# A change to a kernel

A Trainium2 kernel in raw Bass. Each change is traced through the code before it is run; then its result is given, and at the end why.

## The inputs

From the reference program:

~~~python
D_MODEL = 1024
BATCH = 1
SEQ = 256
DEPTH = 2
CHUNK = 64
SB_BLOCK = 128
EPS = 1e-6
GLA_HEADS = 4
GLA_HEAD_K = 64
GLA_HEAD_V = 128
GLA_DK = GLA_HEADS * GLA_HEAD_K
GLA_DV = GLA_HEADS * GLA_HEAD_V
GLA_GATE_RANK = 16
GLA_GATE_NORMALIZER = 16.0
SB_HEADS = 8
SB_HEAD_DIM = 64
SB_D = SB_HEADS * SB_HEAD_DIM
MIX_WIDTH = GLA_DV + SB_D
IN_WIDTH = 2 * GLA_DK + 2 * GLA_DV + GLA_GATE_RANK + 3 * SB_D
CONV_WIDTH = 31
D_FF = -(-8 * D_MODEL // (3 * 256)) * 256
N_EVEN = (DEPTH + 1) // 2
N_ODD = DEPTH // 2
DEPTH_2 = 1
RET_HEADS = 4
RET_QK_DIM = 256
RET_V_DIM = 256
RET_QK = RET_HEADS * RET_QK_DIM
RET_V = RET_HEADS * RET_V_DIM
POOL_WINDOWS = (2, 4, 8, 16)
POOL_GROUPS = 4
POOL_GROUP_DIM = 256
POOL_WIDTH = POOL_GROUPS * POOL_GROUP_DIM
N_BRANCH = 2
IN_WIDTH_2 = 2 * RET_QK + 2 * RET_V + POOL_WIDTH + N_BRANCH * D_MODEL
D_FF_2 = 2816
ROPE_BASE = 10000.0
NORM_EPS = 1e-6
FFN_RES_WEIGHT = 0.5
_drawn_inputs = setup_inputs
def setup_inputs(seed=0):
    out = dict(first_inputs(seed))
    for name, value in second_inputs(seed + 1).items():
        if name != "x":
            out[name + "_2"] = value
    return out
def setup_inputs(seed=0):
    import zlib
    import numpy as np
    out = dict(_drawn_inputs(seed))
    spreads = {}
    factors = {'hy_sb_q_norm': 4.607,
     'hy_sb_k_norm': 5.044,
     'cv_b_pw1': 5.343,
     'cv_ln_b': 5.667,
     'cv_b_pw2': 3.514,
     'norm_ffn1_2': 8.0,
     'norm_mix_2': 5.706,
     'gate_bias_2': 8.0,
     'pool_scale_2': 25.351,
     'norm_ffn2_2': 29.088,
     'norm_final_2': 8.269}
    for name, (base, spread) in spreads.items():
        noise = np.random.default_rng([zlib.crc32(name.encode()), seed]).standard_normal(out[name].shape)
        drawn = base * np.exp(spread * noise) if base else spread * noise
        out[name] = __import__('jax').numpy.asarray(drawn.astype(out[name].dtype))
    for name, factor in factors.items():
        out[name] = (out[name] * factor).astype(out[name].dtype)
    return out
~~~

## The kernel

This version passes the check below. Parts that the changes do not touch are left out, as marked.

~~~python
from contextlib import ExitStack
import concourse.bass as bass
from concourse import mybir
P = 128
D = 1024
T = 256
FC = 11
FAST = 8
UC = 2048
R = 4
S = 4
F32 = mybir.dt.float32
# ... lines 13 to 16 left out
EPS = 1e-6
NK = {"ident": 0, "later": 128, "ones": 256, "mask": 384, "rest": 640, "blk": 768}
NKW = 770
PAR = {"mix0": 0, "ffn0": 8, "mix1": 16, "ffn1": 24, "n1": 32, "nm": 40, "n2": 48, "gla": 56, "gq": 57, "gk": 58,
       "ln_g": 59, "ln_b": 67, "pool": 75}
PARW = 83
UNITS = {"sq": 2, "sk": 2, "sv": 2, "gqk": 2, "gv": 2, "gr": 2, "hout": 4, "ff0": 33, "pw1": 8, "pw2": 4, "ff1": 33,
         "ffa": 33, "p": 4, "pw": 1, "gp": 8, "q": 4, "k": 4, "v": 4, "gret": 4, "gu": 8, "out2": 4, "ffb": 33}
class Signals:
# ... lines 26 to 35 left out
    def up(self, name, *key, by=1):
        n = self.made[name] = self.made.get(name, 0) + by
        if key:
            assert self.counting or self.value[name, key] == n
            self.value[name, key] = n
        return self.sem(name), by
    def at(self, name, *key):
        name, key = self.same.get((name, key), (name, key))
        if self.counting:
            return self.sem(name), self.value.get((name, key), 1)
        return self.sem(name), self.value[name, key]
    def last(self, name):
        return self.sem(name), self.made[name]
    def alias(self, name, key, other, other_key):
        self.same[name, key] = other, other_key
class Banks:
    def __init__(self, signals):
        self.s, self.of, self.before = signals, {}, {}
# ... lines 54 to 56 left out
    def take(self, b, *key):
        self.of[key], self.before[key] = b, self.uses[b]
        self.uses[b] += 1
        return b
# ... lines 61 to 63 left out
    def room(self, *key):
        return self.s.sem(f"empty{self.of[key]}"), self.before[key]
    def full(self, *key):
        return self.s.up(f"full{self.of[key]}", *key)
    def filled(self, *key):
        return self.s.at(f"full{self.of[key]}", *key)
    def empty(self, *key):
        name = f"empty{self.of[key]}"
        self.s.value[name, key] = self.before[key] + 1
        return self.s.sem(name), 1
    def emptied(self, *key):
        return self.s.at(f"empty{self.of[key]}", *key)
class Waits:
    def __init__(self, engine):
        self.engine, self.met = engine, {}
    def wait_ge(self, sem, value):
        if self.met.get(sem.name, 0) < value:
            self.met[sem.name] = value
            self.engine.wait_ge(sem, value)
# ... lines 83 to 87 left out
def build(nc, xin, wst, wg, wg2, cst, par, brow, cosin, rmask, pmat, dft, w_dw, b_dw, out):
    NU = wst.shape[0]
    assert NU == sum(UNITS.values())
    with ExitStack() as ctx:
        def sb(name, shape, dt=F32):
            return ctx.enter_context(nc.sbuf_tensor(name, shape, dt))
        sig = Signals(nc, ctx)
        banks = Banks(sig)
        raw = sb("raw", [P, R, UC])
        whi = sb("whi", [P, S, UC], F32R)
        wlo = sb("wlo", [P, S, UC], F32R)
        xh = sb("xh", [P, 8, T], F32R)
        xl = sb("xl", [P, 8, T], F32R)
        yh = sb("yh", [P, 8, T], F32R)
        yl = sb("yl", [P, 8, T], F32R)
        h = sb("h", [P, 2, D])
        kc = sb("kc", [P, NKW])
        pr = sb("pr", [P, PARW])
        st = sb("st", [P, 96])
        sil = sb("sil", [P, 2, T])
        hid = sb("hid", [P, 2, T])
        AR = sb("AR", [P, 14080])
# ... lines 110 to 112 left out
        ps = [ctx.enter_context(nc.psum_tensor(f"ps{i}", [P, 512], F32)) for i in range(8)]
        nhalf = sb("nhalf", [P, 16])
        sts = [sb(f"state{n}", [P, 2, 256]) for n in range(2)]
        two = sb("two", [P, 2, 256], F32R)
        sums = sb("sums", [P, 4, P])
        rstd, ss = st[:, 0:2], st[:, 2:4]
        junk = AR[:, 13056:14080]
# ... lines 120 to 137 left out
        def tcols(t):
            return slice(P * t, P * t + P)
        def halves(b):
            return ps[b][:, :].rearrange("p (k c) -> p k c", k=2)
        ident = const("ident")
        U, n = {}, 0
# ... lines 144 to 146 left out
        def lo_at(v):
            return sig.at("lo", v)
        def hi(e, q, v):
            if v < NU:
                q.wait_ge(*sig.at("raw%d" % (v % R), v))
                if v >= S:
                    q.wait_ge(*sig.at("used", v - S))
                e.copy(whi[:, v % S, :], raw[:, v % R, :]).then_inc(*sig.up("hi", v))
        def lo(e, q, v):
            if v < NU:
                q.wait_ge(*sig.at("hi", v))
                if v >= S:
                    q.wait_ge(*sig.at("used", v - S))
                e.scalar_tensor_tensor(out=wlo[:, v % S, :], in0=raw[:, v % R, :], scalar=1.0,
                                       in1=whi[:, v % S, :].bitcast(F32), op0=ALU.mult,
                                       op1=ALU.subtract).then_inc(*sig.up("lo", v))
        def piece(v, n, k):
            return v, slice(UC // n * k, UC // n * (k + 1))
        def hi_piece(e, q, v, n, k):
            q.wait_ge(*sig.at(f"raw{v}_{k}", v, k))
            s, cols = piece(v, n, k)
            e.copy(whi[:, s, cols], raw[:, s, cols]).then_inc(*sig.up("hi_piece", v, k))
        def lo_piece(e, q, v, n, k):
            s, cols = piece(v, n, k)
            q.wait_ge(*sig.at("hi_piece", v, k))
            e.tensor_tensor(wlo[:, s, cols], raw[:, s, cols], whi[:, s, cols].bitcast(F32),
                            ALU.subtract).then_inc(*sig.up("lo_piece", v, k))
            if k == n - 1:
                sig.alias("lo", (v,), "lo_piece", (v, k))
        def lo_quarter(e, q, v, k, ready="hi"):
            q.wait_ge(*sig.at(ready, v))
            if v >= S:
                q.wait_ge(*sig.at("used", v - S))
            cols = slice(UC // 4 * k, UC // 4 * k + UC // 4)
# ... lines 181 to 183 left out
        def hi_half(e, q, v, k):
# ... lines 185 to 187 left out
            if v >= S:
                q.wait_ge(*sig.at("used", v - S))
            cols = slice(UC // 2 * k, UC // 2 * k + UC // 2)
            e.copy(whi[:, v % S, cols], raw[:, v % R, cols]).then_inc(*sig.up("hi", v) if k else sig.up("hi_half", v))
        def mm3(e, o, ah, al, bh, bl, start, stop, skip=False):
            e.matmul(o, ah, bh, start=start, stop=False, skip_group_check=skip)
            e.matmul(o, ah, bl, start=False, stop=False, skip_group_check=skip)
            return e.matmul(o, al, bh, start=False, stop=stop, skip_group_check=skip)
        def mm(e, o, a, b, start=True, stop=True, skip=False):
            return e.matmul(o, a, b, start=start, stop=stop, skip_group_check=skip)
        def tr(e, o, i):
            return e.transpose(o, i, ident[0:i.shape[0], 0:i.shape[0]])
        def h_at(stage, t, half):
            if stage is None:
                return sig.at("x0%d" % half if t == 0 else "x1", 0)
            if stage == "bp2":
                return sig.at("h_bias", t, half)
            return banks.emptied("acc", stage, t, half)
        def turn_x(e, q, name, after, t, half, src=None, to="x", ready=None):
            b = banks.take_turn(to, name, t, half)
            q.wait_ge(*banks.room(to, name, t, half))
            q.wait_ge(*(ready or h_at(after, t, half)))
            src = h[:, t, :] if src is None else src
            for i in range(4):
                k = 4 * half + i
                last = tr(e, ps[b][:, 128 * i:128 * i + 128], src[:, 128 * k:128 * k + 128])
            last.then_inc(*banks.full(to, name, t, half))
        def quarter(e, q, key, u, t, j, b, lh, ll, ready):
            if j == 0:
                banks.take(b, key, t)
                q.wait_ge(*banks.room(key, t))
            q.wait_ge(*ready(t, j))
            for k in range(4):
                q.wait_ge(*(sig.at("lo_piece", u + j, k if u + j == 0 else k // 2) if u + j < 2 else lo_at(u + j)))
                kk = 4 * j + k
                s = (u + j) % S
                last = mm3(e, ps[b][:, :], lh[:, kk, tcols(t)], ll[:, kk, tcols(t)], whi[:, s, 512 * k:512 * k + 512],
                           wlo[:, s, 512 * k:512 * k + 512], kk == 0, kk == 7)
            if j == 1:
                last.then_inc(*banks.full(key, t))
                if t == 1:
                    sig.alias("used", (u + 1,), f"full{b}", (key, t))
            elif t == 1:
                last.then_inc(*sig.up("used", u))
        def x_of(name):
            return lambda t, j: banks.emptied("x", name, t, j)
        def chunk(e, q, key, u, ready, bank=(4, 5), lh=xh, ll=xl):
            for t in range(2):
                for j in range(2):
                    quarter(e, q, key, u, t, j, bank[t], lh, ll, ready)
        def out_part(e, q, stage, u, t, k0, lh, ll, acc, first=False, last=False, high=None, low=None):
            q.wait_ge(*lo_at(u))
            if first:
                for half in range(2):
                    banks.take(acc[half], "acc", stage, t, half)
                    q.wait_ge(*banks.room("acc", stage, t, half))
            parts = [(k, half, slice(1024 * k + 512 * half, 1024 * k + 512 * half + 512)) for k in range(2)
                     for half in range(2)]
            if low:
                q.wait_ge(*high)
                for k, half, c in parts:
                    mm(e, ps[acc[half]][:, :], lh[:, k0 + k, tcols(t)], whi[:, u % S, c], first and k == 0, False)
                    mm(e, ps[acc[half]][:, :], lh[:, k0 + k, tcols(t)], wlo[:, u % S, c], False, False)
                q.wait_ge(*low)
# ... lines 252 to 262 stand in the diff
                    sig.alias("used", (u,), f"full{acc[1]}", ("acc", stage, t, 1))
            elif t == 1:
                end.then_inc(*sig.up("used", u))
        ACC = ((0, 1), (2, 3))
        def norm_act(e, q, name, after, t, x_free=None):
            for half in range(2):
                norm_half_act(e, q, name, t, half, x_free)
            norm_square(e, q, name, after, t)
        def norm_half_act(e, q, name, t, half, x_free=None):
# ... lines 272 to 275 left out
            for i in range(4):
                k = 4 * half + i
                last = e.activation(xh[:, k, tcols(t)], ps[b][:, 128 * i:128 * i + 128], ACT.Copy, bias=0.0,
                                    scale=parm(name, k))
            last.then_inc(*sig.up("xh", name, t, half))
        def norm_square(e, q, name, after, t):
            for half in range(2):
                q.wait_ge(*h_at(after, t, half))
            if "sumsq" in sig.made:
                q.wait_ge(*sig.last("sumsq"))
            e.activation(junk, h[:, t, :], ACT.Square, bias=0.0, scale=1.0,
                         accum_out=ss[:, t:t + 1]).then_inc(*sig.up("sumsq", name, t))
# ... lines 288 to 296 left out
        def norm_var(e, q, name, t):
            q.wait_ge(*sig.at("sumsq", name, t))
            e.tensor_scalar(rstd[:, t:t + 1], ss[:, t:t + 1], 1.0 / D, EPS, ALU.mult,
                            ALU.add).then_inc(*sig.up("var", name, t))
# ... lines 301 to 306 left out
        def norm_pool(e, q, name, t):
            q.wait_ge(*sig.at("var", name, t))
            root(e, q, rstd[:, t:t + 1], 1, "rstd", name, t)
        def residual(e, q, stage, before, t, acc, combined=None):
            q.wait_ge(*banks.filled("acc", stage, t, 1))
            for half in range(2):
                cols = slice(512 * half, 512 * half + 512)
                q.wait_ge(*(sig.at("combined", combined, t, half) if combined else h_at(before, t, half)))
                e.tensor_tensor(h[:, t, cols], ps[acc[half]][:, :], h[:, t, cols], ALU.add).then_inc(*banks.empty("acc", stage, t, half))
        def split_turned_act(e, q, to, name, t, half, dh, gain=None, y_free=None):
            q.wait_ge(*banks.filled(to, name, t, half))
            if y_free:
                q.wait_ge(*y_free)
# ... lines 320 to 328 left out
        def split_turned_dve(e, q, to, name, t, half, dh, dl, gain=None):
# ... lines 330 to 341 left out
        FF = {"ffn0": ("ff0", 1.0, "hy", "mix1", "mix0"), "ffn1": ("ff1", 1.0, "cv", "n1", "mix1"),
# ... lines 343 to 356 left out
        def tensor_hidden(e, q, f, j):
            b = banks.take(7 if 0 < j <= FAST else 6, "hid", f, j)
            q.wait_ge(*banks.room("hid", f, j))
# ... lines 360 to 363 left out
            last.then_inc(*banks.full("hid", f, j))
        def tensor_fast(e, q, f, u, j, products):
            s = u % S
            b11, t1, b21, b22 = (slice(512 * k, 512 * k + 512) for k in range(4))
            for p in products:
# ... lines 369 to 371 left out
                if j == 0:
                    banks.take(b, "fast", f, p)
                    q.wait_ge(*banks.room("fast", f, p))
                q.wait_ge(*lo_at(u))
# ... lines 376 to 382 left out
                if j == FAST - 1:
                    last.then_inc(*banks.full("fast", f, p))
                elif p == 6:
                    last.then_inc(*sig.up("used", u))
            if j == FAST - 1 and 6 in products:
                sig.alias("used", (u,), "full6", ("fast", f, 6))
        def tensor_ffn(e, q, f):
            units, weight, before, following, _ = FF[f]
# ... lines 391 to 417 left out
            sig.alias("x_free", (f,), "full5", (f"{f}_in{FC - 1}", 1))
            u = [ff_down(u0, j) for j in range(FAST, FC)]
            for t in range(2):
                q.wait_ge(*sig.at("yl", f, FAST))
                out_part(e, q, f, u[0], t, 2 * (FAST % 4), yh, yl, ACC[t], first=True)
                if t == 0:
                    tensor_hidden(e, q, f, FC - 1)
            for n in range(1, 3):
                q.wait_ge(*sig.at("yl", f, FAST + n))
                out_part(e, q, f, u[n], 0, 2 * ((FAST + n) % 4), yh, yl, ACC[0], last=n == 2)
            out_part(e, q, f, u[1], 1, 2 * ((FAST + 1) % 4), yh, yl, ACC[1])
# ... lines 429 to 436 stand in the diff
            q.wait_ge(*sig.at("rstd", f, t))
            if j:
                q.wait_ge(*sig.at("hid", f, j - 1, t))
            e.activation(sil[:, t, :], ps[banks.of[key, t]][:, 0:256], ACT.Silu, bias=0.0,
                         scale=rstd[:, t:t + 1]).then_inc(*sig.up("sil", f, j, t))
        def scalar_hidden(e, q, f, j):
            q.wait_ge(*banks.filled("hid", f, j))
            q.wait_ge(*sig.at("used", ff_down(U[FF[f][0]], FAST - 2 if j < FAST + 2 else FAST - 1)))
            k0 = 2 * (j % 4)
            e.activation(yh[:, k0:k0 + 2, :], halves(banks.of["hid", f, j]), ACT.Copy, bias=0.0,
                         scale=1.0).then_inc(*sig.up("yh", f, j))
        def scalar_turned(e, q, f, j):
# ... lines 449 to 453 left out
            else:
                q.wait_ge(*sig.at("y_free", FF[f][4]))
            e.activation(turned, ps[banks.of["hid", f, j]][:, :].rearrange("p (k c) -> p k c", k=4), ACT.Copy, bias=0.0,
                         scale=1.0).then_inc(*banks.empty("hid", f, j))
            q.wait_ge(*banks.emptied("hid", f, j))
            if j >= 2:
                q.wait_ge(*sig.at("used", ff_down(U[FF[f][0]], j - 2)))
            else:
                q.wait_ge(*sig.at("y_free", FF[f][4]))
# ... lines 463 to 466 left out
        def scalar_mixed(e, q, f, j):
            v = ff_down(U[FF[f][0]], j)
            q.wait_ge(*sig.at("mixed", v, 3))
            q.wait_ge(*(sig.at("used", ff_down(U[FF[f][0]], j - 1)) if j else sig.at("y_free", FF[f][4])))
            e.copy(mixh, mix).then_inc(*sig.up("mixed_hi", v))
        def scalar_ffn(e, q, f):
            units, weight, before, following, _ = FF[f]
# ... lines 474 to 499 left out
            q.wait_ge(*sig.at("mixed_lo", ff_down(u0, FAST - 1)))
            e.activation(fastw[0], ps[FAST_BANK[0]][:, :], ACT.Copy, bias=0.0, scale=1.0).then_inc(*banks.empty("fast", f, 0))
# ... lines 502 to 525 left out
        def vector_gate_ffn(e, q, f, j, t):
# ... lines 527 to 529 left out
            q.wait_ge(*sig.at("rstd", f, t))
            if weight != 1.0:
                scale = st[:, 92 + t:93 + t]
                if j == 0:
                    e.tensor_scalar(scale, rstd[:, t:t + 1], weight, None, ALU.mult).then_inc(*sig.up("scale", f, t))
# ... lines 535 to 542 left out
        def vector_hidden(e, q, f, j):
            k0 = 2 * (j % 4)
# ... lines 545 to 556 left out
        def vector_mix(e, q, f, j):
# ... lines 558 to 564 left out
            else:
                q.wait_ge(*sig.at("y_free", FF[f][4]))
# ... lines 567 to 581 left out
        def vector_combine(e, q, f, steps):
            before = FF[f][2]
            c0, c1 = fastw
            def product(p):
                return ps[FAST_BANK[p]][:, :]
            def part(t, half):
                q.wait_ge(*h_at(before, t, half))
                q.wait_ge(*banks.filled("x", f, t, half))
                q.wait_ge(*sig.at("sumsq", f, t))
                return h[:, t, 512 * half:512 * half + 512]
            for step in steps:
                if step == 0:
                    q.wait_ge(*banks.filled("fast", f, 1))
                    o = part(0, 0)
                    e.tensor_tensor(o, product(1), o, ALU.add).then_inc(*banks.empty("fast", f, 1))
                if step == 1:
# ... lines 598 to 600 left out
                    e.tensor_tensor(o, o, c0, ALU.add).then_inc(*sig.up("combined", f, 0, 0))
                    q.wait_ge(*sig.at("combined", f, 0, 0))
                    q.wait_ge(*banks.filled("fast", f, 5))
                    e.tensor_tensor(c0, product(5), c0, ALU.add).then_inc(*banks.empty("fast", f, 5))
                    q.wait_ge(*banks.emptied("fast", f, 5))
                    q.wait_ge(*banks.filled("fast", f, 6))
                    e.tensor_tensor(c1, product(6), c0, ALU.add).then_inc(*banks.empty("fast", f, 6))
                if step == 2:
                    q.wait_ge(*banks.emptied("fast", f, 6))
                    q.wait_ge(*banks.filled("fast", f, 4))
                    e.tensor_tensor(c0, product(4), c0, ALU.add).then_inc(*sig.up("v"))
                    o = part(1, 0)
                    e.tensor_tensor(o, o, c1, ALU.add).then_inc(*sig.up("v"))
                    o = part(1, 1)
                    e.tensor_tensor(o, o, c1, ALU.add).then_inc(*sig.up("v"))
                    q.wait_ge(*sig.last("v"))
                    o = part(0, 1)
                    e.tensor_tensor(o, o, c0, ALU.add).then_inc(*sig.up("v"))
# ... lines 619 to 623 left out
                    e.tensor_tensor(o, product(4), o, ALU.add).then_inc(*banks.empty("fast", f, 4))
# ... lines 625 to 630 left out
        def vector_ffn(e, q, f):
            units, weight, before, following, _ = FF[f]
# ... lines 633 to 804 left out
        def scalar_gate_log(e, q):
# ... lines 806 to 810 left out
            e.activation(e1, e1, ACT.Exp, bias=0.0, scale=-1.0).then_inc(*sig.up("a"))
            q.wait_ge(*sig.last("a"))
            e.activation(e1, e1, ACT.Ln, bias=1.0, scale=1.0).then_inc(*sig.up("gate_ln", 0))
# ... lines 814 to 817 left out
        def tensor_decays(e, q):
            b = banks.take_turn("rest")
            q.wait_ge(*banks.room("rest"))
# ... lines 821 to 823 left out
            last.then_inc(*banks.full("rest"))
            b = banks.take_turn("decay")
            q.wait_ge(*banks.room("decay"))
# ... lines 827 to 830 left out
            last.then_inc(*banks.full("decay"))
        def scalar_decays(e, q):
            q.wait_ge(*banks.filled("rest"))
            q.wait_ge(*sig.at("log_a", 0))
            e.activation(e1, ps[banks.of["rest",]][:, :], ACT.Exp, bias=0.0, scale=1.0 / 16).then_inc(*banks.empty("rest"))
# ... lines 836 to 840 left out
        def tensor_z_scores(e, q, i):
# ... lines 842 to 844 left out
            q.wait_ge(*banks.room("z", i))
# ... lines 846 to 849 left out
            mm(e, ps[0][:, 256:384], kT[:, 128:256], qT[:, 128:256]).then_inc(*banks.full("z", i))
        def scalar_z_scores(e, q, i):
# ... lines 852 to 857 left out
            e.activation(w, ps[0][:, 0:384], ACT.Abs, bias=0.0, scale=1.0).then_inc(*sig.up("a"))
            q.wait_ge(*sig.last("a"))
            e.activation(w, w, ACT.Exp, bias=0.0, scale=-1.0).then_inc(*sig.up("a"))
            q.wait_ge(*sig.last("a"))
            e.activation(w, w, ACT.Ln, bias=1.0, scale=1.0).then_inc(*sig.up("z_ln", i))
# ... lines 863 to 874 left out
        def tensor_z_between(e, q, i):
            kp, bt = zbufs[i % 2][1], ps[1]
            banks.take(1, "between", i)
            q.wait_ge(*banks.room("between", i))
# ... lines 879 to 881 left out
            mm(e, bt[:, 256:384], const("later"), kp[:, 256:384], start=False, stop=True,
               skip=True).then_inc(*banks.full("between", i))
        def vector_z_between(e, q, i):
            ls, kp, w = zbufs[i % 2]
            q.wait_ge(*banks.filled("between", i))
            e.tensor_tensor(w, ls, ps[1][:, 0:384], ALU.add).then_inc(*banks.empty("between", i))
        def scalar_z_between(e, q, i):
            w = zbufs[i % 2][2]
            q.wait_ge(*banks.emptied("between", i))
            e.activation(w, w, ACT.Exp, bias=0.0, scale=1.0).then_inc(*sig.up("z_exp", i))
# ... lines 892 to 895 left out
        def tensor_z_values(e, q, i):
            w = zbufs[i % 2][2]
            bk, c0, rows = 2 + i // 4, 256 * (i // 2 % 2), slice(64 * (i % 2), 64 * (i % 2) + 64)
            if i % 4 == 0:
                banks.take(bk, "sb", i // 4)
                q.wait_ge(*banks.room("sb", i // 4))
# ... lines 902 to 906 left out
            mm(e, ps[bk][rows, c0 + 128:c0 + 256], svn[:, 1, hc], w[:, 256:384], start=False, stop=True,
               skip=True).then_inc(*(banks.full("sb", i // 4) if i % 4 == 3 else sig.up("z_read", i)))
# ... lines 909 to 917 left out
        def tensor_turn_q(e, q):
            b = banks.take_turn("gqT")
            q.wait_ge(*banks.room("gqT"))
# ... lines 921 to 926 left out
            last.then_inc(*banks.full("gqT"))
# ... lines 928 to 937 left out
        def tensor_state(e, q, n):
# ... lines 939 to 941 left out
            q.wait_ge(*banks.room("update", n))
# ... lines 943 to 947 left out
            last.then_inc(*banks.full("update", n))
        def vector_state(e, q, n):
            b = banks.of["update", n]
            q.wait_ge(*banks.filled("update", n))
            if n == 0:
                q.wait_ge(*sig.at("zeros", 1))
# ... lines 954 to 970 left out
        def tensor_queried(e, q, n):
# ... lines 972 to 974 left out
            q.wait_ge(*banks.room("queried", n))
# ... lines 976 to 979 left out
            last.then_inc(*banks.full("queried", n))
        def scalar_queried(e, q, n):
            t, c = divmod(n, 2)
            rows = slice(64 * c, 64 * c + 64)
            q.wait_ge(*banks.filled("queried", n))
            e.activation(mixn[rows, t, 0:512], ps[banks.of["queried", n]][rows, :], ACT.Copy, bias=0.0,
                         scale=1.0).then_inc(*banks.empty("queried", n))
        def vector_gla_norm(e, q, t):
# ... lines 988 to 990 left out
            s4 = st[:, 32 + 4 * t:36 + 4 * t]
# ... lines 992 to 994 left out
            e.tensor_tensor(tp, m, m, ALU.mult).then_inc(*sig.up("v"))
            q.wait_ge(*sig.last("v"))
            e.tensor_reduce(s4, tp.rearrange("p (h d) -> p h d", h=4), AXX, ALU.add).then_inc(*sig.up("v"))
            q.wait_ge(*sig.last("v"))
            e.tensor_scalar(s4, s4, 1.0 / 128, EPS, ALU.mult, ALU.add).then_inc(*sig.up("gla_var", t))
            q.wait_ge(*sig.at("gla_rstd", t))
            e.tensor_tensor(m3, m3, s4.unsqueeze(2).to_broadcast([P, 4, 128]), ALU.mult).then_inc(*sig.up("gla_normed", t))
# ... lines 1002 to 1029 stand in the diff
            quarter(e, q, "sk", u, 0, 1, 4, xh, xl, x)
            quarter(e, q, "sk", u, 1, 0, 5, xh, xl, x)
            tensor_heads(e, q, "sq", 0)
            quarter(e, q, "sk", u, 1, 1, 5, xh, xl, x)
            u = U["sv"]
            quarter(e, q, "sv", u, 0, 0, 4, xh, xl, x)
            tensor_heads(e, q, "sq", 1)
            quarter(e, q, "sv", u, 0, 1, 4, xh, xl, x)
# ... lines 1038 to 1044 left out
            u = U["gqk"]
# ... lines 1046 to 1092 left out
            u = U["hout"]
            q.wait_ge(*banks.emptied("sb", 0))
            out_part(e, q, "hy", u, 0, 4, yh, yl, HACC[0], first=True)
            tensor_z_values(e, q, 7)
            out_part(e, q, "hy", u, 1, 4, yh, yl, HACC[1], first=True)
            q.wait_ge(*banks.emptied("sb", 1))
            out_part(e, q, "hy", u + 1, 0, 6, yh, yl, HACC[0])
            turn_x(e, q, "mix", None, 0, 0, mixn[:, 0, :], "y", sig.at("gla_out", 0))
            out_part(e, q, "hy", u + 1, 1, 6, yh, yl, HACC[1])
            turn_x(e, q, "mix", None, 1, 0, mixn[:, 1, :], "y", sig.at("gla_out", 1))
            q.wait_ge(*banks.emptied("y", "mix", 0, 0))
            out_part(e, q, "hy", u + 2, 0, 0, yh, yl, HACC[0])
            out_part(e, q, "hy", u + 3, 0, 2, yh, yl, HACC[0], last=True)
            q.wait_ge(*banks.emptied("y", "mix", 1, 0))
            out_part(e, q, "hy", u + 2, 1, 0, yh, yl, HACC[1])
            turn_x(e, q, "ffn0", "hy", 0, 0)
            turn_x(e, q, "ffn0", "hy", 0, 1)
# ... lines 1110 to 1119 stand in the diff
            hi_piece(e, q, 1, 2, 1)
# ... lines 1121 to 1128 stand in the diff
            scalar_heads(e, q, "sq", 1)
            q.wait_ge(*sig.at("ld_wg", 0))
            e.copy(wgh[:, 0:128], wgr).then_inc(*sig.up("wg_hi", 0))
            e.copy(wgh[:, 128:256], wgr)
            e.copy(wgl[:, 128:256], wgr).then_inc(*sig.up("wg_pad", 0))
            q.wait_ge(*sig.at("ld_const", 0))
            hi(e, q, 5)
            scalar_heads(e, q, "sk", 0)
            hi(e, q, 6)
            scalar_heads_turned(e, q, "sq", 0)
            scalar_heads(e, q, "sk", 1)
            hi(e, q, 7)
            scalar_heads_turned(e, q, "sq", 1)
# ... lines 1142 to 1185 left out
            for t in range(2):
                q.wait_ge(*banks.emptied("gr", t))
                e.activation(srn[:, t, :], srn[:, t, :], ACT.Silu, bias=0.0, scale=1.0).then_inc(*sig.up("gr_silu", t))
            hi(e, q, 15)
            hi(e, q, 16)
            split_turned_act(e, q, "y", "mix", 0, 0, yh, parm("gla"))
            split_turned_act(e, q, "y", "mix", 1, 0, yh, parm("gla"))
            hi(e, q, 17)
# ... lines 1194 to 1202 stand in the diff
            lo_piece(e, q, 1, 2, 1)
            norm_half_dve(e, q, "mix0", 1, 0)
# ... lines 1205 to 1212 stand in the diff
            vector_heads(e, q, "sq", 1)
            q.wait_ge(*sig.at("wg_hi", 0))
            e.tensor_tensor(wgl[:, 0:128], wgr, wgh[:, 0:128].bitcast(F32), ALU.subtract).then_inc(*sig.up("wg_lo", 0))
            q.wait_ge(*sig.at("ld_const", 0))
            lo(e, q, 5)
            vector_heads(e, q, "sk", 0)
            lo(e, q, 6)
            vector_heads(e, q, "sk", 1)
# ... lines 1221 to 1278 left out
        def gpsimd_hybrid(e, q):
            for n in range(2):
                e.memset(sts[n][:, :, :], 0.0).then_inc(*sig.up("zeros", n))
# ... lines 1282 to 1338 left out
        def tensor_prepare(e, q, m):
            q.wait_ge(*sig.at("wk_lo", 0))
            q.wait_ge(*sig.at("ek_lo", 0))
            for half in range(2):
                b = banks.take(2 + half, "spec", m, half)
                q.wait_ge(*banks.room("spec", m, half))
                f0, n = MS[m]
                mm(e, ps[b][0:n, :], ek[0:96, f0:f0 + n],
                   wk[0:96, 512 * half:512 * half + 512]).then_inc(*banks.full("spec", m, half))
        def vector_glu_sum(e, q, j, t):
# ... lines 1349 to 1352 left out
            q.wait_ge(*sig.at("rstd", "mix1", t))
            e.scalar_tensor_tensor(out=glu[:, t, :], in0=ps[4 + t][:, :], scalar=rstd[:, t:t + 1],
                                   in1=bp1[:, 512 * j:512 * j + 512], op0=ALU.mult,
                                   op1=ALU.add).then_inc(*banks.empty("pw1", j, t))
# ... lines 1357 to 1364 left out
        def scalar_glu(e, q, j, t):
# ... lines 1366 to 1369 left out
            q.wait_ge(*sig.at("y_free", "ffn0"))
            e.copy(uh[:, t, 256 * j:256 * j + 256], glu[:, t, 0:256]).then_inc(*sig.up("u_hi", j, t))
        def freq_at(c, m):
            if c == 0:
                b, c0, group = (6, 7, 3)[m], 0, m
            else:
                b, c0, group = (None, (6, 7), (4, 5))[c][m // 2], 256 * (m % 2), m // 2
            return b, c0, group
        def tensor_forward(e, q, c):
            at, n = CH[c]
            for t in range(2):
                for j in range(at // 256, (at + n) // 256):
                    q.wait_ge(*sig.at("u_lo", j, t))
                for m in range(3):
                    b, c0, group = freq_at(c, m)
                    first = m == 0 or freq_at(c, m - 1)[2] != group
                    if t == 0 and first:
                        banks.take(b, "freq", c, group)
                        q.wait_ge(*banks.room("freq", c, group))
# ... lines 1389 to 1392 left out
                    if t == 1 and (m == 2 or freq_at(c, m + 1)[2] != group):
                        last.then_inc(*banks.full("freq", c, group))
# ... lines 1395 to 1421 left out
        def freq_part(c, m):
            at, n = CH[c]
            src = (prod[:, 0, 0:n], prod[:, 2, 0:n], spec[0:65, 2, at:at + n])[m]
# ... lines 1425 to 1428 left out
        def scalar_freq(e, q, c):
            for m in range(3):
                hi_, _, src = freq_part(c, m)
# ... lines 1432 to 1440 left out
        def vector_freq(e, q, c):
            for m in range(3):
                hi_, lo_, src = freq_part(c, m)
# ... lines 1444 to 1447 left out
        def tensor_inverse(e, q, c):
            at, n = CH[c]
            for t in range(2):
                b = banks.take(conv_bank(t, c), "conv", t, c)
                q.wait_ge(*banks.room("conv", t, c))
                for m in range(3):
                    q.wait_ge(*sig.at("freq_lo", c, m))
                    h_, l_, _ = freq_part(c, m)
# ... lines 1456 to 1458 left out
        def vector_stats(e, q, t, part):
            c = max(0, part - 1)
            b, c0 = conv_bank(t, c), 256 if part == 1 else 0
# ... lines 1462 to 1487 left out
        def scalar_silu(e, q, t):
            for half in range(2):
# ... lines 1490 to 1492 left out
                for i in range(4):
                    c = 4 * half + i
                    d = e.activation(act[:, c, tcols(t)], ps[b][:, P * i:P * i + P], ACT.Silu, scale=parm("ln_g", c),
                                     bias=parm("ln_b", c))
# ... lines 1497 to 1655 left out
        def gpsimd_conv(e, q):
            norm_pool(e, q, "mix1", 1)
            q.wait_ge(*sig.at("ld_bp2", 0))
            for t in range(2):
                for half in range(2):
                    cols = slice(512 * half, 512 * half + 512)
# ... lines 1662 to 1687 left out
        def tensor_pooled(e, q, g):
# ... lines 1689 to 1693 left out
            for c in (2 * g, 2 * g + 1):
                o = 256 * (c % 2)
                cols = slice(P * c, P * c + P)
# ... lines 1697 to 1816 left out
        def tensor_ret_values(e, q, i):
            vc = slice(256 * i, 256 * i + 256)
            s, c0 = sc[i % 2], 256 * (i % 2)
# ... lines 1820 to 1912 left out
            tensor_rotary_turn(e, q, "k0", 0)
            quarter(e, q, "q1", RU["q1"], 0, 0, 4, xh, xl, x)
            quarter(e, q, "q1", RU["q1"], 0, 1, 4, xh, xl, x)
            tensor_rotary_turn(e, q, "k0", 1)
# ... lines 1917 to 2049 left out
        def vector_ret(e, q):
# ... lines 2051 to 2123 left out
            lo(e, q, RU["out"] + 4)
            lo(e, q, RU["out"] + 5)
            residual(e, q, "ret", "n1", 0, RACC[0])
            norm_dve(e, q, "n2", 0)
            residual(e, q, "ret", "n1", 1, RACC[1])
            lo(e, q, RU["out"] + 6)
        def gpsimd_ret(e, q):
            norm_pool(e, q, "nm", 1)
# ... lines 2132 to 2184 stand in the diff
            load(raw[:, 2, :], wst[2], "raw2", 2)
            load(raw[:, 3, :], wst[3], "raw3", 3)
            load(wg2s, wg2, "ld_wg2")
            load(bg, brow["b_gate"], "ld_bg")
            for v in range(R, NU):
                if v == U["ff0"] + 9:
                    q.wait_ge(*sig.at("y_free", "mix0"))
                    load(wk_raw[0:96, :], w_dw, "ld_w_dw")
                    load(ar(11008, 1728), dft, "ld_dft")
                if v == U["ff0"] + 12:
                    load(spec[64:65, 2, :], b_dw, "ld_b_dw")
                if v == U["ff0"] + 31:
                    q.wait_ge(*sig.at("used", ff_down(U["ff0"], FAST - 1)))
                    load(bp1, brow["b_pw1"], "ld_bp1")
                if v == U["pw1"] + 2:
                    for t in range(2):
                        for half in range(2):
                            q.wait_ge(*sig.at("combined", "ffn0", t, half))
                    load(bp2, brow["b_pw2"], "ld_bp2")
                if v == R0 + 4:
                    q.wait_ge(*sig.at("used", ff_down(U["ffa"], FAST - 1)))
                    load(gb, brow["gate_bias"], "ld_gb")
                    load(cosn.rearrange("p a b c -> p (a b c)"), cosin, "ld_cs")
                    load(rm.rearrange("p a b -> p (a b)"), rmask, "ld_rm")
                    load(pm.rearrange("p a b -> p (a b)"), pmat, "ld_pm")
                q.wait_ge(*lo_at(v - R))
                load(raw[:, v % R, :], wst[v], "raw%d" % (v % R), v)
            q.wait_ge(*sig.at("used", ff_down(U["ffb"], FAST - 1)))
# ... lines 2213 to 2223 stand in the diff
            tensor_conv(e, q)
            tensor_ffn(e, q, "ffn1")
            tensor_ffn(e, q, "n1")
            tensor_ret(e, q)
            tensor_ffn(e, q, "n2")
        def scalar_program(e, q):
            scalar_hybrid(e, q)
# ... lines 2231 to 2235 left out
            scalar_ffn(e, q, "n2")
# ... lines 2237 to 2262 left out
        def _(e):
            sync_program(e, Waits(e))
        @block.tensor
        def _(e):
            tensor_program(e, Waits(e))
        @block.scalar
        def _(e):
            scalar_program(e, Waits(e))
        @block.vector
        def _(e):
            vector_program(e, Waits(e))
        @block.gpsimd
        def _(e):
            gpsimd_program(e, Waits(e))
def constants():
    import numpy as np
    i = np.arange(128)
    cst = np.zeros((128, NKW), np.float32)
# ... lines 2281 to 2286 left out
    half = 128
# ... lines 2288 to 2335 left out
def layout(i):
    import numpy as np
    cst, cosin, rmask, pmat, dft = constants()
# ... lines 2339 to 2371 left out
    def cols(x):
# ... lines 2373 to 2375 left out
    par = np.concatenate([
# ... lines 2377 to 2410 left out
~~~

## The check

Each version is built for the chip and then run in the instruction-level simulator with its race detector on. The run must end, and the outputs must be finite and agree with the reference within bounds. A version can fail by a data race, a semaphore race, a deadlock, NaN or inf, wrong values, a read of memory that it has not written, or a refusal by the build. The simulator fills memory that was never written with NaN and refuses most reads of bytes that still belong to an earlier tile.

## Change 1, to the kernel above

~~~diff
--- before.py
+++ after.py
@@ -252,11 +252,9 @@
                 for k, half, c in parts:
                     end = mm(e, ps[acc[half]][:, :], ll[:, k0 + k, tcols(t)], whi[:, u % S, c], False, False)
             else:
-                for k, half, c in (sorted(parts, key=lambda x: x[1]) if last and stage == "n2" and t == 1 else parts):
+                for k, half, c in parts:
                     end = mm3(e, ps[acc[half]][:, :], lh[:, k0 + k, tcols(t)], ll[:, k0 + k, tcols(t)],
                               whi[:, u % S, c], wlo[:, u % S, c], first and k == 0, last and k == 1)
-                    if (last and stage == "n2") and t == 1 and k == 1 and half == 0:
-                        end.then_inc(*banks.full("acc", stage, t, 0))
             if last:
                 end.then_inc(*banks.full("acc", stage, t, 1))
                 if t == 1:
@@ -429,8 +427,20 @@
             if following:
                 for half in range(2):
                     turn_x(e, q, following, f, 0, half)
-            out_part(e, q, f, u[2], 1, 2 * ((FAST + 2) % 4), yh, yl, ACC[1], last=True)
+            if following:
+                out_part(e, q, f, u[2], 1, 2 * ((FAST + 2) % 4), yh, yl, ACC[1], last=True)
+            else:
+                tensor_last(e, q, f, u[2], 2 * ((FAST + 2) % 4))
             sig.alias("y_free", (f,), "full3", ("acc", f, 1, 1))
+        def tensor_last(e, q, f, u, k0):
+            q.wait_ge(*lo_at(u))
+            for n, (half, c0, w) in enumerate(((0, 0, 512), (1, 0, 256), (1, 256, 256))):
+                for k in range(2):
+                    c = slice(1024 * k + 512 * half + c0, 1024 * k + 512 * half + c0 + w)
+                    end = mm3(e, ps[ACC[1][half]][:, c0:c0 + w], yh[:, k0 + k, tcols(1)], yl[:, k0 + k, tcols(1)],
+                              whi[:, u % S, c], wlo[:, u % S, c], False, n != 1 and k == 1, skip=half == 1)
+                end.then_inc(*(sig.up("last_middle", 0) if n == 1 else banks.full("acc", f, 1, half)))
+            sig.alias("used", (u,), f"full{ACC[1][1]}", ("acc", f, 1, 1))
         def scalar_gate_ffn(e, q, f, j, t):
             key = f"{f}_in{j}"
             q.wait_ge(*banks.filled(key, t))
@@ -1002,28 +1012,51 @@
         def gpsimd_gla_norm(e, q, t):
             q.wait_ge(*sig.at("gla_var", t))
             root(e, q, st[:, 32 + 4 * t:36 + 4 * t], 4, "gla_rstd", t)
+        def tensor_warm(e, n):
+            for _ in range(n):
+                mm(e, ps[5][:, 0:256], sts[0][:, 0, 0:P], sts[0][:, 0, :])
+        def tensor_high(e, q, t, j):
+            q.wait_ge(*sig.at("xh", "mix0", t, j))
+            for k in range(4):
+                q.wait_ge(*sig.at("hi_piece", j, k if j == 0 else k // 2))
+                mm(e, ps[4 + t][:, :], xh[:, 4 * j + k, tcols(t)], whi[:, j, 512 * k:512 * k + 512], j == 0 and k == 0, False)
+        def tensor_high_low(e, q, t, j):
+            for k in range(4):
+                q.wait_ge(*sig.at("lo_piece", j, k if j == 0 else k // 2))
+                mm(e, ps[4 + t][:, :], xh[:, 4 * j + k, tcols(t)], wlo[:, j, 512 * k:512 * k + 512], False, False)
+        def tensor_low_high(e, q, t, j):
+            q.wait_ge(*banks.emptied("x", "mix0", t, j))
+            for k in range(4):
+                last = mm(e, ps[4 + t][:, :], xl[:, 4 * j + k, tcols(t)], whi[:, j, 512 * k:512 * k + 512], False,
+                          j == 1 and k == 3)
+            return last
         def tensor_hybrid(e, q):
             x = x_of("mix0")
+            q.wait_ge(*sig.at("zeros", 0))
+            tensor_warm(e, 2)
             q.wait_ge(*sig.at("ld_ident", 0))
             turn_x(e, q, "mix0", None, 0, 0)
-            u = U["sq"]
+            turn_x(e, q, "mix0", None, 0, 1)
+            tensor_warm(e, 1)
             banks.take(4, "sq", 0)
             q.wait_ge(*banks.room("sq", 0))
-            q.wait_ge(*sig.at("xh", "mix0", 0, 0))
-            for k in range(4):
-                q.wait_ge(*sig.at("hi_piece", 0, k))
-                mm(e, ps[4][:, :], xh[:, k, 0:P], whi[:, 0, 512 * k:512 * k + 512], k == 0, False)
-            turn_x(e, q, "mix0", None, 0, 1)
-            q.wait_ge(*x(0, 0))
-            for k in range(4):
-                q.wait_ge(*sig.at("lo_piece", 0, k))
-                mm(e, ps[4][:, :], xh[:, k, 0:P], wlo[:, 0, 512 * k:512 * k + 512], False, False)
-                mm(e, ps[4][:, :], xl[:, k, 0:P], whi[:, 0, 512 * k:512 * k + 512], False, False)
+            tensor_high(e, q, 0, 0)
+            tensor_high_low(e, q, 0, 0)
+            tensor_low_high(e, q, 0, 0)
             turn_x(e, q, "mix0", None, 1, 0)
+            tensor_high(e, q, 0, 1)
             turn_x(e, q, "mix0", None, 1, 1)
-            quarter(e, q, "sq", u, 0, 1, 4, xh, xl, x)
-            quarter(e, q, "sq", u, 1, 0, 5, xh, xl, x)
-            quarter(e, q, "sq", u, 1, 1, 5, xh, xl, x)
+            tensor_high_low(e, q, 0, 1)
+            tensor_low_high(e, q, 0, 1).then_inc(*banks.full("sq", 0))
+            banks.take(5, "sq", 1)
+            q.wait_ge(*banks.room("sq", 1))
+            for j in range(2):
+                tensor_high(e, q, 1, j)
+            for j in range(2):
+                tensor_high_low(e, q, 1, j)
+            tensor_low_high(e, q, 1, 0).then_inc(*sig.up("used", 0))
+            tensor_low_high(e, q, 1, 1).then_inc(*banks.full("sq", 1))
+            sig.alias("used", (1,), "full5", ("sq", 1))
             q.wait_ge(*sig.at("ld_const", 0))
             u = U["sk"]
             quarter(e, q, "sk", u, 0, 0, 4, xh, xl, x)
@@ -1110,10 +1143,14 @@
             out_part(e, q, "hy", u + 3, 1, 2, yh, yl, HACC[1], last=True)
             sig.alias("y_free", ("mix0",), "full0", ("acc", "hy", 1, 1))
         def scalar_hybrid(e, q):
+            e.dma_start(ident, cst[:, 0:P]).then_inc(*sig.up("ld_ident", 0, by=16))
+            e.dma_start(pr[:, :], par).then_inc(*sig.up("ld_par", 0, by=16))
+            e.dma_start(h[:, 0, 512:1024], xin[0][:, 512:1024]).then_inc(*sig.up("x01", 0, by=16))
             e.preload_act_table_set("natural_log_exp_and_others")
+            hi_piece(e, q, 0, 4, 0)
             q.wait_ge(*sig.at("ld_par", 0))
             norm_half_act(e, q, "mix0", 0, 0)
-            for k in range(4):
+            for k in range(1, 4):
                 hi_piece(e, q, 0, 4, k)
             norm_half_act(e, q, "mix0", 0, 1)
             hi_piece(e, q, 1, 2, 0)
@@ -1121,8 +1158,8 @@
             norm_half_act(e, q, "mix0", 1, 0)
             norm_half_act(e, q, "mix0", 1, 1)
             norm_square(e, q, "mix0", None, 0)
+            hi(e, q, 2)
             norm_square(e, q, "mix0", None, 1)
-            hi(e, q, 2)
             hi(e, q, 3)
             scalar_heads(e, q, "sq", 0)
             hi(e, q, 4)
@@ -1194,9 +1231,10 @@
             norm_act(e, q, "ffn0", "hy", 0, sig.at("x_free", "mix0"))
             hi(e, q, 18)
         def vector_hybrid(e, q):
+            lo_piece(e, q, 0, 4, 0)
             q.wait_ge(*sig.at("ld_par", 0))
             norm_half_dve(e, q, "mix0", 0, 0)
-            for k in range(4):
+            for k in range(1, 4):
                 lo_piece(e, q, 0, 4, k)
             norm_half_dve(e, q, "mix0", 0, 1)
             lo_piece(e, q, 1, 2, 0)
@@ -1205,8 +1243,8 @@
             norm_half_dve(e, q, "mix0", 1, 1)
             e.tensor_scalar(gq8, parm("gq"), 0.125, None, ALU.mult).then_inc(*sig.up("gq8", 0))
             norm_var(e, q, "mix0", 0)
+            lo(e, q, 2)
             norm_var(e, q, "mix0", 1)
-            lo(e, q, 2)
             lo(e, q, 3)
             vector_heads(e, q, "sq", 0)
             lo(e, q, 4)
@@ -2132,53 +2170,56 @@
             gpsimd_ret_norm(e, q, 0)
             gpsimd_ret_norm(e, q, 1)
             norm_pool(e, q, "n2", 0)
-        ms = st[:, 84:86]
+        ms = st[:, 84:88]
+        LEFT = 640
+        LAST = (slice(0, 512), slice(512, 768), slice(768, 1024))
         fin = ar(0, 1024)
         res = ar(1024, 2, D)
         def scalar_out(e, q):
             norm_square(e, q, "out", "n2", 0)
-            for half in range(2):
-                q.wait_ge(*h_at("n2", 1, half))
-                q.wait_ge(*(sig.at("sumsq", "out", 0) if half == 0 else sig.at("mean_half", 0)))
-                e.activation(junk[:, 512 * half:512 * half + 512], h[:, 1, 512 * half:512 * half + 512], ACT.Square, bias=0.0,
-                             scale=1.0 / 32, accum_out=ms[:, half:half + 1]).then_inc(*sig.up("mean_half", half))
+            for n, cols in enumerate(LAST):
+                q.wait_ge(*sig.at("last_sum", n))
+                q.wait_ge(*(sig.at("mean_part", n - 1) if n else sig.at("sumsq", "out", 0)))
+                e.activation(junk[:, cols], h[:, 1, cols], ACT.Square, bias=0.0, scale=1.0 / 32,
+                             accum_out=ms[:, n:n + 1]).then_inc(*sig.up("mean_part", n))
             q.wait_ge(*sig.at("rstd", "out", 1))
-            q.wait_ge(*sig.at("gained", 1, 1))
-            e.activation(res[:, 1, 512:1024], res[:, 1, 512:1024], ACT.Copy, bias=0.0,
+            q.wait_ge(*sig.at("gained", 2))
+            e.activation(res[:, 1, LEFT:D], res[:, 1, LEFT:D], ACT.Copy, bias=0.0,
                          scale=rstd[:, 1:2]).then_inc(*sig.up("out_right", 1))
+            q.wait_ge(*sig.at("out_right", 1))
+            e.dma_start(out[1][:, LEFT:D], res[:, 1, LEFT:D]).then_inc(*sig.up("stored_right", 1, by=16))
         def vector_out(e, q):
             norm_var(e, q, "out", 0)
             q.wait_ge(*sig.at("rstd", "out", 0))
             q.wait_ge(*sig.at("ld_fin", 0))
             e.scalar_tensor_tensor(out=res[:, 0, :], in0=h[:, 0, :], scalar=rstd[:, 0:1], in1=fin, op0=ALU.mult,
                                    op1=ALU.mult).then_inc(*sig.up("out", 0))
-            for half in range(2):
-                cols = slice(512 * half, 512 * half + 512)
-                q.wait_ge(*banks.filled("acc", "n2", 1, half))
-                q.wait_ge(*sig.at("combined", "n2", 1, half))
-                e.tensor_tensor(h[:, 1, cols], ps[ACC[1][half]][:, :], h[:, 1, cols],
-                                ALU.add).then_inc(*banks.empty("acc", "n2", 1, half))
-                q.wait_ge(*h_at("n2", 1, half))
-                e.tensor_tensor(res[:, 1, cols], h[:, 1, cols], fin[:, cols], ALU.mult).then_inc(*sig.up("gained", 1, half))
-            for half in range(2):
-                q.wait_ge(*sig.at("mean_half", half))
+            for n, cols in enumerate(LAST):
+                q.wait_ge(*(banks.filled("acc", "n2", 1, n // 2) if n != 1 else sig.at("last_middle", 0)))
+                q.wait_ge(*sig.at("combined", "n2", 1, (n + 1) // 2))
+                src = ps[ACC[1][0]][:, :] if n == 0 else ps[ACC[1][1]][:, 256 * n - 256:256 * n]
+                e.tensor_tensor(h[:, 1, cols], src, h[:, 1, cols], ALU.add).then_inc(*sig.up("last_sum", n))
+                q.wait_ge(*sig.at("last_sum", n))
+                e.tensor_tensor(res[:, 1, cols], h[:, 1, cols], fin[:, cols], ALU.mult).then_inc(*sig.up("gained", n))
+                if n == 1:
+                    for half in range(2):
+                        q.wait_ge(*sig.at("mean_part", half))
+                    e.tensor_scalar(ms[:, 3:4], ms[:, 0:1], ms[:, 1:2], EPS, ALU.add, ALU.add).then_inc(*sig.up("mean_first", 0))
+            q.wait_ge(*sig.at("mean_part", 2))
+            q.wait_ge(*sig.at("mean_first", 0))
             q.wait_ge(*sig.at("rstd", "n2", 1))
-            e.tensor_scalar(rstd[:, 1:2], ms[:, 0:1], ms[:, 1:2], EPS, ALU.add, ALU.add).then_inc(*sig.up("var", "out", 1))
+            e.tensor_tensor(rstd[:, 1:2], ms[:, 3:4], ms[:, 2:3], ALU.add).then_inc(*sig.up("var", "out", 1))
             q.wait_ge(*sig.at("rstd", "out", 1))
-            q.wait_ge(*sig.at("gained", 1, 0))
-            e.tensor_scalar(res[:, 1, 0:512], res[:, 1, 0:512], rstd[:, 1:2], None, ALU.mult).then_inc(*sig.up("out_left", 1))
+            q.wait_ge(*sig.at("gained", 1))
+            e.tensor_scalar(res[:, 1, 0:LEFT], res[:, 1, 0:LEFT], rstd[:, 1:2], None, ALU.mult).then_inc(*sig.up("out_left", 1))
         def sync_program(e, q):
             def load(dst, src, name, key=0):
                 e.dma_start(dst, src).then_inc(*sig.up(name, key, by=16))
             load(h[:, 0, 0:512], xin[0][:, 0:512], "x00")
-            load(pr[:, :], par, "ld_par")
-            load(ident, cst[:, 0:P], "ld_ident")
             for v, n in ((0, 4), (1, 2)):
                 for k in range(n):
                     s, cols = piece(v, n, k)
                     e.dma_start(raw[:, v, cols], wst[v][:, cols]).then_inc(*sig.up(f"raw{v}_{k}", v, k, by=16))
-                if v == 0:
-                    load(h[:, 0, 512:1024], xin[0][:, 512:1024], "x01")
             load(h[:, 1, :], xin[1], "x1")
             load(wgr, wg, "ld_wg")
             load(kc[:, P:NKW], cst[:, P:NKW], "ld_const")
@@ -2213,11 +2254,10 @@
             load(fin, brow["norm_final"], "ld_fin")
             q.wait_ge(*sig.at("out", 0))
             e.dma_start(out[0], res[:, 0, :]).then_inc(*sig.up("stored", 0, by=16))
-            for half in range(2):
-                cols = slice(512 * half, 512 * half + 512)
-                q.wait_ge(*sig.at(("out_left", "out_right")[half], 1))
-                e.dma_start(out[1][:, cols], res[:, 1, cols]).then_inc(*sig.up("stored", 1, half, by=16))
-            q.wait_ge(*sig.at("stored", 1, 1))
+            q.wait_ge(*sig.at("out_left", 1))
+            e.dma_start(out[1][:, 0:LEFT], res[:, 1, 0:LEFT]).then_inc(*sig.up("stored", 1, by=16))
+            q.wait_ge(*sig.at("stored", 1))
+            q.wait_ge(*sig.at("stored_right", 1))
         def tensor_program(e, q):
             tensor_hybrid(e, q)
             tensor_ffn(e, q, "ffn0")
~~~

### Trace

1. The hunks in order.
- `out_part`: drops the sorted order and the early `full` for stage n2, t 1.
- `tensor_ffn`: the last piece for an f without `following` goes to new `tensor_last`, which touches banks 2 and 3, semaphore `last_middle` and an alias of `used`.
- `tensor_hybrid`: warm matmuls into bank 5 from `sts[0]`; the sq product is split into `tensor_high`, `tensor_high_low` and `tensor_low_high` on banks 4 and 5.
- `scalar_hybrid` and `vector_hybrid`: three DMAs move to the scalar queue, piece 0 comes before the norm half, and unit 2 goes between the two squares and between the two variances.
- The tail: `ms` widens to 4 columns, the last row tile is handled in three column parts 512/256/256, and the output is split at 640.
- `sync_program`: the moved loads are gone, and the right part is stored from the scalar queue.

2. Warm matmuls. `q.wait_ge(*sig.at("zeros", 0))` follows the gpsimd memset of `sts[0]`, so the operands are written. Shapes are [128,128] and [128,256] into `ps[5][:, 0:256]`, start and stop both true. Could stale sums reach sq? For t 1, `tensor_high` passes `j == 0 and k == 0`, true on its first matmul, so bank 5 restarts there over 512 columns. Could the state update overwrite `sts[0]` under the warm read? `vector_state` waits `filled("update", n)`, a later PE increment, and the Trainium skill's tensor engine page says matmuls complete in program order. The banks used by `take_turn` are in left-out lines; nothing printed puts a turn in bank 5.

3. sq, t 0. High j 0 waits `xh` (0,0) and `hi_piece` (0,k), high-low waits `lo_piece`, and low-high waits `emptied("x", "mix0", 0, 0)`. Then j 1 runs likewise, with stop at j 1, k 3. The three products xh·whi, xh·wlo and xl·whi are all there, 8 k each, so the sum is that of `mm3`. `full4` is raised once. For t 1: high j 0,1; high-low j 0,1; low-high j 0 raises `used` for 0 after every read of slot 0; low-high j 1 raises full5, the alias for unit 1. Complete.

4. Can the start deadlock? Scalar order: piece (0,0), norm half (0,0), pieces (0,1..3), norm half (0,1), pieces (1,0),(1,1), norm half (1,0). PE turns (0,0) and (0,1) first, then needs high (0,0), which scalar supplies with no further turn. Turn (1,0) follows low-high (0,0), whose `emptied` comes from the second DVE step. Before turn (1,1), high (0,1) needs `xh` (0,1) and pieces (1,0),(1,1), all ahead of norm half (1,0) on scalar. DVE order matches. No cycle.

5. Moved DMAs. `ld_ident`, `ld_par` and `x01` each keep their own semaphore at 16, and consumers wait on `sig.at` of those names. `h_at(None, 0, 1)` gives `x01`. The scalar piece (0,0) waits `raw0_0`, and DVE's `lo_piece` waits `hi_piece`, which follows the load. Closed.

6. Unit 2. Scalar: sumsq 0, hi 2, sumsq 1. DVE: var 0 waits sumsq 0, lo 2 waits hi 2, var 1 waits sumsq 1. Orders agree; raw2 is loaded without waiting for these.

7. `tensor_last`, f = n2, banks `ACC[1]` = (2, 3). Trip n 0: half 0, bank 2 columns 0:512, weights 0:512 and 1024:1536, stop at k 1, raises full2. Trip n 1: half 1, `c0` 0, bank 3 columns 0:256, weights 512:768 and 1536:1792, no stop, raises `last_middle`. Trip n 2: half 1, `c0` 256, bank 3 columns 256:512, weights 768:1024 and 1792:2048, stop at k 1, raises full3. The operand `yl` for FAST+2 was waited for in the loop before. Values are right, and half 1 carries `skip`.

8. Who reads bank 3, and when? `vector_out`, n 1, waits `sig.at("last_middle", 0)` and `combined` (n2,1,1), then runs `e.tensor_tensor(h[:, 1, cols], src, ...)` with `src = ps[ACC[1][1]][:, 0:256]`. PE, after the increment on the sixth matmul into 0:256, goes straight on with six matmuls of 256 columns into `ps[3][:, 256:512]`. Is there a wait between? `tensor_last` has only `q.wait_ge(*lo_at(u))` at its top. Nothing makes PE wait for `last_sum` 1, and DVE does not wait for full3 before this read.

9. Are disjoint columns enough? Bytes do not overlap, but both accesses cover all 128 partitions of bank 3, so they share bank and quadrant. The Trainium skill's PSUM page says a TensorE write and a VectorE read in one bank × quadrant collide even at disjoint columns, with an error and wrong data, and that the guard must be by bank. The removed version split by whole banks: half 0 in bank 2 was read while half 1 ran in bank 3. The new 256-column split is the first printed place where DVE reads a bank that PE is still filling. In time, the second group is six matmuls of 256 columns, issued at once after the semaphore. If DVE is ready when `last_middle` rises, the read starts during them; if it is late, it may miss them, but nothing orders the two.

10. The rest of the tail. n 0 reads bank 2 after full2; PE then writes only bank 3. n 2 reads 256:512 after full3. Scalar part n waits `last_sum` n; DVE's n 1 waits mean parts 0 and 1, both of which scalar can finish. `ms[:, 3:4]` adds parts 0, 1 and EPS; `rstd` then adds part 2 after `mean_first`. The factor 1/32 squared gives 1/1024. Columns 86 and 87 of `st` have no printed other user. `gained` 1 covers 0:768 for the left 0:640, and `gained` 2 covers the right 640:1024. Stores wait `out_left` and `out_right`, and sync waits both completions. No fault in these waits and sums.

11. Weighing. The start rewrites close by their waits, and the tail arithmetic closes. What stays open is bank 3 between `last_middle` and full3: a DVE read and PE writes in one PSUM bank with no order either way. The check counts a PSUM bank conflict as a race, so the forecast is a race there. The remaining doubt is whether the detector judges by bank or by bytes, and whether the timing makes them meet.

Verdict before the run: it fails with a data race (chance of passing: 36 in 100).

### Result

The version failed with a data race.

~~~text
PsumBankConflict: PSUM bank conflict (core 0): DVE READ(ps3) and the earlier PE WRITE(ps3) both use PSUM bank 3, partitions 0-31, and nothing orders them: the earlier instruction is PE instruction #5419 and engine DVE is only synchronized with PE instructions through #5413.
Prior Instruction I-6654 :  PE Matmult out=[dt.float32@ps3_set+256:[[512, 128], [1, 256]]] in=[dt.float32r@whi_set+1792:[[8192, 128], [1, 256]], dt.float32r@yl_set+1408:[[2048, 128], [1, 128]]] start_tensor_calc=False stop_tensor_calc=True tile_size=(128, 128) tile_position=(0, 0)  update:S[full3]++1
Current Instruction I-10783 : DVE TensorTensor wait:S[empty4]>=35 out=[dt.float32@h_set+1536:[[2048, 128], [1, 256]]] in=[dt.float32@ps3_set:[[512, 128], [1, 256]], dt.float32@h_set+1536:[[2048, 128], [1, 256]]] op=AluOpType.add  update:S[last_sum]++1
~~~

## Trying a fix

Steps 8 and 9 found this: DVE I-10783 reads `ps3` columns 0:256 after #5413 raised `last_middle`, while PE #5419, I-6654, writes `ps3_set+256` and raises `full3`. The repair must order the middle read after `full3`; bank 3 already holds both parts' earlier sums.

~~~diff
--- before.py
+++ after.py
@@ -440,5 +440,6 @@
                     end = mm3(e, ps[ACC[1][half]][:, c0:c0 + w], yh[:, k0 + k, tcols(1)], yl[:, k0 + k, tcols(1)],
                               whi[:, u % S, c], wlo[:, u % S, c], False, n != 1 and k == 1, skip=half == 1)
-                end.then_inc(*(sig.up("last_middle", 0) if n == 1 else banks.full("acc", f, 1, half)))
+                if n != 1:
+                    end.then_inc(*banks.full("acc", f, 1, half))
             sig.alias("used", (u,), f"full{ACC[1][1]}", ("acc", f, 1, 1))
         def scalar_gate_ffn(e, q, f, j, t):
@@ -2196,5 +2197,5 @@
                                    op1=ALU.mult).then_inc(*sig.up("out", 0))
             for n, cols in enumerate(LAST):
-                q.wait_ge(*(banks.filled("acc", "n2", 1, n // 2) if n != 1 else sig.at("last_middle", 0)))
+                q.wait_ge(*banks.filled("acc", "n2", 1, (n + 1) // 2))
                 q.wait_ge(*sig.at("combined", "n2", 1, (n + 1) // 2))
                 src = ps[ACC[1][0]][:, :] if n == 0 else ps[ACC[1][1]][:, 256 * n - 256:256 * n]
~~~

The index `(n + 1) // 2` gives 0, 1, 1, so both reads of bank 3 follow `full3`, raised by PE's last matmul there, and the read of bank 2 follows `full2`. PE waits for nothing new, so no cycle arises. `last_middle` loses its only wait and its increment together. The three column parts and the split at `LEFT` stay. What remains is a fault later in the tail, perhaps a left-out user of `st` columns 86 and 87, which seems unlikely. Chance of passing: 88 in 100.

The patched version stopped with an error in the simulator.

~~~text
RuntimeError: Attempt to read from psum tensor ps3 but that data is in the middle of an accumulation group. 
~~~

### A second try, on top of the first

The first fault is gone: no bank conflict is reported. Another shows that it hid. The message names `ps3` but no instruction; likely it is DVE's read for n 1, the first of bank 3 in `vector_out`. `out_part` accumulates there over all 512 columns without `skip`. In `tensor_last`, `n != 1 and k == 1` gives no stop to columns 0:256, and the only stop covers 256:512, with `skip=half == 1`. The group is still open over the columns that n 1 reads, and waiting for `full3` does not help. A repair can close the group over the whole bank. A stop on each piece would rest on how stops under `skip` act; one 512-column product per k, as half 0 has, does not. With both reads behind `full3`, PE's cut serves nothing.

~~~diff
--- before.py
+++ after.py
@@ -435,11 +435,10 @@
         def tensor_last(e, q, f, u, k0):
             q.wait_ge(*lo_at(u))
-            for n, (half, c0, w) in enumerate(((0, 0, 512), (1, 0, 256), (1, 256, 256))):
+            for half in range(2):
                 for k in range(2):
-                    c = slice(1024 * k + 512 * half + c0, 1024 * k + 512 * half + c0 + w)
-                    end = mm3(e, ps[ACC[1][half]][:, c0:c0 + w], yh[:, k0 + k, tcols(1)], yl[:, k0 + k, tcols(1)],
-                              whi[:, u % S, c], wlo[:, u % S, c], False, n != 1 and k == 1, skip=half == 1)
-                if n != 1:
-                    end.then_inc(*banks.full("acc", f, 1, half))
+                    c = slice(1024 * k + 512 * half, 1024 * k + 512 * half + 512)
+                    end = mm3(e, ps[ACC[1][half]][:, :], yh[:, k0 + k, tcols(1)], yl[:, k0 + k, tcols(1)],
+                              whi[:, u % S, c], wlo[:, u % S, c], False, k == 1)
+                end.then_inc(*banks.full("acc", f, 1, half))
             sig.alias("used", (u,), f"full{ACC[1][1]}", ("acc", f, 1, 1))
         def scalar_gate_ffn(e, q, f, j, t):
~~~

Each half now ends with a stop over its whole bank, in the form that the earlier kernel used for its half-first order, so both reads of bank 3 meet a closed group. The weight columns are 512:1024 and 1536:2048 for half 1, so the sums are unchanged. `full2` and `full3` are raised once each and the alias of `used` still holds. A later fault in the three-part mean or the split store could still have been hidden, but their waits close. Chance of passing: 91 in 100.

The patched version passed the check.

The run confirms that the bank conflict and the open accumulation group are both gone in the simulator; the patched version was not run on a chip. The order through `full3` cures the conflict. It gives up the overlap of the middle part's sum with PE's last products, and the second try gives up PE's 256-column cut, while DVE keeps three parts. The first try's "must" was too strong for the conflict alone: a wait on PE for `last_sum` 1 before its products into columns 256:512 would also order the two; it was not run. The first try ran the wait with the cut products and met the open group. No run tested whether a stop per piece under `skip` would have served.

## Why change 1 failed

The rule that decides the first fault is in the Trainium skill's PSUM page: a TensorE write and a VectorE access are kept apart by bank and quadrant, and disjoint columns do not help. Before the change, the early read took half 0 in bank 2 while PE filled bank 3, and the read of bank 3 waited for the end of its last matmul.

The second fault has a rule of the simulator: a read is refused while the data is in an open accumulation group. The old `out_part` ended half 1 with a stop over the whole bank.

A chip would be exposed to the first fault: the page records an error and wrong data for overlapping accesses at disjoint columns. Whether the two meet in time was not run. The missing stop is another matter, since the same page says that `last_mm` has no observable effect on hardware. With the wait on `full3` already in place the sums in bank 3 were complete when DVE read them, so for a chip the second try mends no fault and only satisfies the simulator's rule.

The trace in hindsight. The forecast of a data race was right. Steps 8 and 9 decided it and hold: "Nothing makes PE wait for `last_sum` 1, and DVE does not wait for full3 before this read", then the rule by bank and quadrant. Step 11's doubt whether the detector judges by bank or bytes is settled: by bank and partitions. Its doubt about timing did not matter to the detector, which asks for an order.

The second fault was in sight in step 7, which notes "no stop" for trip n 1 and `skip` for half 1, but did not ask whether the group is closed over columns 0:256 when they are read. The first try kept that line and met it; the patched version closes the bank with uncut products. Step 2 leaned on left-out `take_turn` lines for bank 5, and no run reported a fault there.

To carry over. When an accumulation is split into column groups so that VectorE can start early, check that the group still being written lies in another PSUM bank or quadrant than the one read, or that waits order the read and the writes; disjoint columns of one bank and quadrant do not separate them. For the simulator, check also, where a group is accumulated without `skip`, that a stop has closed it over every column that is read.
